# A change to a kernel

A Trainium2 kernel in raw Bass. Each change is traced through the code before it is run; then its result is given, and at the end why.

## The inputs

From the reference program:

~~~python
D_MODEL = 1024
BATCH = 1
SEQ = 256
DEPTH = 2
N_EVEN = (DEPTH + 1) // 2
N_ODD = DEPTH // 2
EPS = 1e-6
ROPE_THETA = 10000.0
Q_BLOCK = 128
GDN_HEADS = 4
GDN_DK = 128
GDN_DV = 128
GDN_CONV = 4
GDN_CHUNK = 64
GDN_QK = GDN_HEADS * GDN_DK
GDN_V = GDN_HEADS * GDN_DV
GDN_CONV_CH = 2 * GDN_QK + GDN_V
MOBA_HEADS = 4
MOBA_DH = 128
MOBA_BLOCK = 256
MOBA_TOPK = 3
MOBA_W = MOBA_HEADS * MOBA_DH
HY_SIZES = (GDN_CONV_CH, GDN_V, GDN_HEADS, GDN_HEADS, MOBA_W, MOBA_W, MOBA_W)
HY_IN = sum(HY_SIZES)
HY_SPLITS = tuple(int(i) for i in np.cumsum(HY_SIZES)[:-1])
HY_OUT = GDN_V + MOBA_W
MLA_HEADS = 8
MLA_Q_RANK = 512
MLA_KV_RANK = 256
MLA_NOPE = 128
MLA_ROPE = 64
MLA_V = 128
MLA_IN = MLA_Q_RANK + MLA_KV_RANK + MLA_ROPE
PEER_HEADS = 8
PEER_NKEYS = 128
PEER_EXPERTS = PEER_NKEYS * PEER_NKEYS
PEER_DKEY = 256
PEER_TOPK = 16
PEER_TOK_CHUNK = 128
GRID_W = 64
HEAD_DIM = 64
ATT_Q_HEADS = 8
ATT_KV_HEADS = 2
ATT_Q_W = ATT_Q_HEADS * HEAD_DIM
HY_WIDTH = 512
HY_ORDER = 2
def setup_inputs(seed=0):
    out = dict(first_inputs(seed))
    for name, value in second_inputs(seed + 1).items():
        if name != "x":
            out[name + "_2"] = value
    return out
def setup_inputs(seed=0):
    import zlib
    import numpy as np
    out = dict(_drawn_inputs(seed))
    spreads = {}
    factors = {'norm_mix': 4.912,
     'norm_ffn': 3.372,
     'gdn_o_norm': 6.533,
     'mla_q_norm': 8.0,
     'mla_kv_norm': 8.0,
     'ln_mix_2': 3.016,
     'attn_qnorm_2': 8.0,
     'attn_knorm_2': 8.0,
     'hy_b1_2': 5.589,
     'hy_b2_2': 4.136,
     'hy_b3_2': 3.303,
     'hy_freq_2': 8.0,
     'gla_b_lr_2': 2.879,
     'gla_onorm_2': 6.891,
     'ln_x_2': 8.0,
     'ln_mem_2': 8.0,
     'x_qnorm_2': 8.0,
     'x_knorm_2': 8.0,
     'ln_mlp_2': 3.728}
    for name, (base, spread) in spreads.items():
        noise = np.random.default_rng([zlib.crc32(name.encode()), seed]).standard_normal(out[name].shape)
        drawn = base * np.exp(spread * noise) if base else spread * noise
        out[name] = jnp.asarray(drawn.astype(out[name].dtype))
    for name, factor in factors.items():
        out[name] = (out[name] * factor).astype(out[name].dtype)
    return out
~~~

## The kernel

This version passes the check below. Parts that the changes do not touch are left out, as marked.

~~~python
from contextlib import ExitStack
import concourse.bass as bass
from concourse import mybir
import numpy as np
F32 = mybir.dt.float32
F32R = mybir.dt.float32r
I32 = mybir.dt.int32
U32 = mybir.dt.uint32
ALU = mybir.AluOpType
ACT = mybir.ActivationFunctionType
AX = mybir.AxisListType.X
P = 128
# ... lines 13 to 23 left out
PEER_H, PEER_K, NKEY = 8, 16, 128
# ... lines 25 to 29 left out
GRP = 4
# ... lines 31 to 103 left out
def two_blocks(nc, a, upto=99):
    ctx = ExitStack()
    with ctx:
        S = Signals(nc, ctx)
# ... lines 108 to 114 left out
        with nc.sbuf_tensor("big", [P, NKEY * T], F32) as big:
# ... lines 116 to 163 left out
        TE, VE, SE, GE, SP = nc.tensor, nc.vector, nc.scalar, nc.gpsimd, nc.sync
# ... lines 165 to 186 left out
        before = {}
# ... lines 188 to 333 left out
        def split_high():
# ... lines 335 to 341 left out
            SE.activation(high_part(p, w), w, ACT.Copy).then_inc(S["w_high"], 1)
# ... lines 343 to 349 left out
        def split_x_act(src, x_high, ready=None, per=2):
            for c in range(0, src.shape[1], 2):
                if ready:
                    SE.wait_ge(S[ready], S.nth(SE, ready, per))
                SE.activation(x_high[:, c:c + 2, :], src[:, c:c + 2, :], ACT.Copy).then_inc(S["x_high"], 1)
# ... lines 355 to 376 left out
        def evict_act(dst, func=ACT.Copy, frees="act_freed", scale=1.0, n=1):
# ... lines 378 to 706 left out
        def mod_sp():
            mod = a["mod_w"][0].rearrange("(c p) n -> p c n", p=P)
            SP.wait_ge(S["roots_ready"], 2)
            for p in range(HMOD):
                if p >= 2:
                    SP.wait_ge(S["mod_sum"], p - 1)
                seg = 2 + p // DC
                SP.dma_start(mod_late_in[p % 2], mod[:, p % DC, seg * D:(seg + 1) * D])\
                    .then_inc(S[f"mod_in_{p % 2}"], 16)
        def mod_cols_pe(seg):
            TE.wait_ge(S["mod_sum"], DC * (seg + 1))
            b = acquire("act")
            for j in range(DC):
                m = mm(ps[:, b, j:j + 1], mod_late[seg % 2][:, j * P:(j + 1) * P], C["ones"][:, 0:1],
# ... lines 721 to 723 left out
        def mod_pieces_dve(lo, hi):
            for p in range(lo, hi):
                seg, c = p // DC, p % DC
                total, part = mod_late[seg % 2], mod_late_in[p % 2]
                VE.wait_ge(S[f"mod_in_{p % 2}"], 16 * (p // 2 + 1))
                if c == 0:
                    if seg >= 2:
                        VE.wait_ge(S["mod_part"], EARLY + seg - 1)
# ... lines 732 to 736 left out
        def mod_cols_act(seg):
            c = 16 + DC * seg
            SE.activation(modv[:, c:c + DC], take("act")[:, 0:DC], ACT.Copy).then_inc(S["mod_part"], 1)
# ... lines 740 to 1044 left out
        def hybrid_act():
# ... lines 1046 to 1057 left out
            def qkv_in(i):
                t = take("act").rearrange("p (c n) -> p c n", n=T)
                SE.activation(z.pad[:, 2 * i:2 * i + 2, 4:260], t, ACT.Copy).then_inc(S["act_step"], 1)
                SE.wait_ge(S["act_step"], S.nth(SE, "act_step"))
                for u in range(2):
                    signal = "qkv_out" if u else "act_step"
                    SE.activation(z.conv[:, 2 * i + u, :], t[:, u, :], ACT.Copy,
# ... lines 1065 to 1120 left out
            for r in range(ROUNDS):
                k = 2 if r == ROUNDS - 1 else 4
                got = [take("act") for _ in range(k)]
                for j, t in enumerate(got):
                    SE.activation(g4((z.N, z.NT)[j // 2], j % 2), t.rearrange("p (c n) -> p c n", c=4),
                        ACT.Copy).then_inc(S["powers"], 1)
# ... lines 1127 to 1473 left out
            def latent_norm(lat, n, gain):
                norm_dve()
                for c in range(n):
                    signal = "latent_ready" if c == n - 1 else "dve_step"
                    VE.scalar_tensor_tensor(out=lat[:, c, :], in0=lat[:, c, :], scalar=V[gain][:, c:c + 1],
                        in1=z.rs[:, 0, :], op0=ALU.mult, op1=ALU.mult).then_inc(S[signal], 1)
                    VE.wait_ge(S[signal], S.nth(VE, signal))
            latent_norm(z.ckv, 2, "kv_norm")
            split_x_dve(z.ckv, z.ckv_low, z.ckv_high)
            split_low()
            split_low()
            latent_norm(z.cq, 4, "q_norm")
            split_x_dve(z.cq, z.cq_low, z.cq_high)
            VE.wait_ge(S["tables"], S.nth(VE, "tables", 2))
            VE.wait_ge(S["kr_in"], S.nth(VE, "kr_in"))
            rotate_dve(z.kr, 1, z.cos, z.sin, z.tmp, "dve_step")
            split_low()
            split_low()
            VE.wait_ge(S["qr_in"], S.nth(VE, "qr_in", 2))
            rotate_dve(z.qr, 4, z.cos, z.sin, z.tmp, "q_rotated")
            split_low()
            def out(i):
                VE.tensor_copy(h[:, i, :], take("dve")[:, 0:T]).then_inc(S["o_out"], 1)
                VE.wait_ge(S["o_out"], S.nth(VE, "o_out"))
            def between(i):
                if i in (1, 3):
                    split_low()
            attention_dve(MLA_H, z.p, causal, 192 ** -0.5, z.st, out, between)
            split_x_dve(h, h_low, z.h_high)
            for b in range(4):
                if b < 2:
                    split_low()
                gated_bank(b, mod_cols(1, 2))
            x_complete()
        def peer_places():
            z, r = Z(), Scratch(False)
            z.sq, z.rs = r.mat(8), r.mat(1)
            z.q = r.mat(HP)
            tail = [PEER_TAIL * T]
            def late(n):
                v = big[:, tail[0]:tail[0] + n]
                tail[0] += n
                return v
            g16 = lambda v: v.rearrange("p (g k) -> p g k", k=16)
            z.sc = late(TM * HP * NKEY).rearrange("p (m g n) -> p m g n", m=TM, g=HP)
            z.cand = late(PEER_H * T).rearrange("p (g n) -> p g n", g=PEER_H)
            z.eq = late(PEER_H * T).rearrange("p (g k a) -> p g k a", g=PEER_H, a=16)
            z.s, z.i = g16(late(HP * 16)), g16(late(HP * 16))
            z.iu = g16(late(HP * 16).bitcast(U32))
            z.top, z.pa, z.pb = (g16(late(PEER_H * 16)) for _ in range(3))
            z.pu, z.pv = (g16(late(PEER_H * 16).bitcast(U32)) for _ in range(2))
            assert tail[0] <= NKEY * T
            at = AFTER_EXPERTS
            z.chosen = []
            for _ in range(TM):
                z.chosen.append([g16(uvr[:, at + 128 * k:at + 128 * (k + 1)]) for k in range(3)])
                at += 384
            z.gates = [z.chosen[t][2] for t in range(TM)]
            z.sum = uvr[:, at:at + 8]
            z.by_token = uvr[:, at + 8:at + 8 + 3 * T].rearrange("p (w t) -> p w t", w=3)
            assert at + 8 + 3 * T <= UV_RING * UV_W
            return z
        PEER_TAIL = 88
        EXPERTS, HIGHS, PRODUCTS, HOTS, TILES = 5, 3, 4, 2, 3
        AFTER_EXPERTS = 6 * D
        zp = peer_places()
        chunks = big[:].rearrange("p (j t) -> p j t", t=T)
        by_token = zp.by_token
        NG = T // GRP
        EXPED, TURNED, GATED = 48, 52, 56
        h_kept = slice(256, 256 + DC * T)
        h_high = consts_r[:, h_kept]
        h_low_all = ht_r[:]
        parts_of = lambda v: v.rearrange("p (c n) -> p c n", n=T)
        hot_pair = [hot[:, k * 1024:(k + 1) * 1024].rearrange("p (w t n) -> p w t n", w=2, n=P) for k in range(HOTS)]
        prod_high = [hot_r[:, k * T:(k + 1) * T] for k in range(PRODUCTS)]
        prod_low = [hot_r[:, 1024 + k * T:1024 + (k + 1) * T] for k in range(PRODUCTS)]
        sums = hot[:].rearrange("p (b n) -> p b n", n=512)
        sum_banks = (4, 6, 5, 7)
        experts_high = [high_r[:, 0:D], high_r[:, D:2 * D], uvr_r[:, EXPERTS * D:(EXPERTS + 1) * D]]
# ... lines 1554 to 1559 stand in the diff
            return uvr[:, e % EXPERTS * D:(e % EXPERTS + 1) * D]
        def expert_low(e):
            return uvr_r[:, e % EXPERTS * D:(e % EXPERTS + 1) * D]
        def expert_high(e):
            return experts_high[e % HIGHS]
        def expert_in(L, e):
            s = e % EXPERTS
            per_layer = len(range(s, 2 * NKEY, EXPERTS))
            return S[f"expert_in_{s}"], 16 * (per_layer * L + e // EXPERTS + 1)
        def three_passes(out, w_high, w_low, x_high, x_low, start, stop, **kw):
            mm(out, w_high, x_high, start=start, stop=False, **kw)
            mm(out, w_high, x_low, start=False, stop=False, **kw)
            return mm(out, w_low, x_high, start=False, stop=stop, **kw)
        NE = 2 * NKEY
        NASIDE = NKEY - GATED
        u_base = {}
        def peer_pe(L):
            z = zp
            block_norm_pe(z.sq)
            split_linear("peer_q", parts_of(h_high), h_low, DC, HP * P, "act", "peer_q_in", first="x_split")
            i_, w = next_weight("sub_keys")
            TE.wait_ge(S["peer_q_in"], expected["peer_q_in"])
            for t in range(TM):
                for g0 in range(0, HP, 4):
                    b = acquire("act")
                    for g in range(g0, g0 + 4):
                        m = mm(ps[:, b, (g - g0) * P:(g - g0 + 1) * P], z.q[:, g, t * P:(t + 1) * P], w[:, g, :],
                               start=True, stop=True)
                    m.then_inc(S["tile_for_act"], 1)
                    frees(b, "key_scores")
            last_use(i_, ("key_scores", expected["key_scores"]))
            for b in range(8):
                if b in freed_by:
                    TE.wait_ge(S[freed_by[b][0]], freed_by[b][1])
            base = u_base[L] = acquired["act"]
            def products(j):
                TE.wait_ge(S["expert_split"], NE * L + j + 1)
                if j >= 4:
                    TE.wait_ge(S["gelu_taken"], NKEY * L + j - 3)
                w_low, w_high = expert_low(j), expert_high(j)
                for c in range(DC):
                    e, t = slice(c * P, (c + 1) * P), slice(c * T, (c + 1) * T)
                    m = three_passes(ps[:, (base + j) % 4, 0:T], w_high[:, e], w_low[:, e], h_high[:, t],
                                     h_low_all[:, t], start=(c == 0), stop=(c == DC - 1))
                m.then_inc(S["tile_for_act"], 1)
            def gates(n):
                TE.wait_ge(S["hot_ready"], NG * L + n + 1)
                if n >= TILES:
                    TE.wait_ge(S["gates_out"], NG * L + n - TILES + 1)
                for t in range(GRP):
                    m = mm(ps[:, 4 + n % TILES, t * P:(t + 1) * P], hot_pair[n % HOTS][:, 0, t, :],
                           hot_pair[n % HOTS][:, 1, t, :], start=True, stop=True)
                m.then_inc(S["gate_tile"], 1)
            for j in range(TURNED):
                products(j)
            TE.wait_ge(S["chosen"], L + 1)
            for t in range(TM):
                for k, v in enumerate(z.chosen[t]):
                    m = TE.transpose(ps[:, 4 + t, k * P:(k + 1) * P], v.rearrange("p g k -> p (g k)"), C["ident"])
                m.then_inc(S["tile_for_dve"], 1)
            acquired["dve"] += TM
            for j in range(TURNED, GATED):
                products(j)
            TE.wait_ge(S["chosen_turned"], TM * (L + 1))
            for n in range(NG):
                products(GATED + n)
                gates(n)
            for j in range(GATED + NG, NKEY):
# ... lines 1628 to 1634 stand in the diff
                TE.wait_ge(S["product_split"], NKEY * L + m_ + 1)
                p_high, p_low = prod_high[m_ % PRODUCTS], prod_low[m_ % PRODUCTS]
                for t in range(TM):
                    tok = slice(t * P, (t + 1) * P)
                    for n in range(2):
                        f, out = slice(n * 512, (n + 1) * 512), ps[:, 4 + 2 * t + n, :]
                        mm(out, p_high[:, tok], expert_high(e)[:, f], start=False, stop=False, skip_group_check=True)
                        mm(out, p_high[:, tok], expert_low(e)[:, f], start=False, stop=False, skip_group_check=True)
                        m = mm(out, p_low[:, tok], expert_high(e)[:, f], start=False, stop=False, skip_group_check=True)
# ... lines 1644 to 1651 stand in the diff
                               C["ones"][:, 0:1], start=True, stop=True)
                    m.then_inc(S["mod_cols"], 1)
            for n in range(2):
                TE.wait_ge(S["sums_left"], 2 * L + n + 1)
                TE.wait_ge(S["sums_right"], 2 * L + n + 1)
                for k in range(2):
                    b = 4 + 2 * k + n
                    for c in range(2):
                        for t in range(TM):
                            m = TE.transpose(ps[:, b, c * T + t * P:c * T + (t + 1) * P],
                                             sums[:, 2 * t + n, (2 * k + c) * P:(2 * k + c + 1) * P], C["ident"])
                    m.then_inc(S["tile_for_dve"], 1)
            acquired["dve"] += 4
            for b in range(4):
                freed_by[b] = ("gelu_taken", NKEY * (L + 1))
                freed_by[sum_banks[b]] = ("sums_read", 4 * L + b + 1)
            if L == 0:
                freed_by[0] = ("mod_read", 1)
        def peer_act(L):
            z = zp
            block_norm_act(z.sq, z.rs, "residual_in", split_high)
            split_shifted_act(parts_of(h_high), mod_cols(L, 3))
            split_high()
            for i, dst in enumerate(pairs(z.q)):
                evict_act([dst], frees="peer_q_in")
                if i + 2 < HP // 2:
                    split_high()
            def weight_high(e):
                SE.wait_ge(*expert_in(L, e))
                if e >= NKEY + HIGHS:
                    SE.wait_ge(S["experts_used"], NKEY * L + e - HIGHS - NKEY + 1)
                SE.activation(expert_high(e), expert(e), ACT.Copy).then_inc(S["expert_high"], 1)
            weight_high(0)
            weight_high(1)
            evict_act([z.sc[:, t, g:g + 4, :] for t in range(TM) for g in range(0, HP, 4)], frees="key_scores", n=8)
            weight_high(2)
            base = taken["act"]
            def activations(j):
                SE.wait_ge(S["tile_for_act"], base + j + 1)
                t = ps[:, (base + j) % 4, :]
                if j < GATED:
                    SE.activation(chunks[:, j, :], t[:, 0:T], ACT.Gelu).then_inc(S["gelu_taken"], 1)
                else:
                    SE.activation(t[:, T:2 * T], t[:, 0:T], ACT.Gelu).then_inc(S["gelu_aside"], 1)
            def scale_hot(n):
                SE.wait_ge(S["hot_raw"], NG * L + n + 1)
                for t in range(GRP):
# ... lines 1699 to 1708 stand in the diff
                if j == EXPED:
                    SE.wait_ge(S["top_shifted"], S.nth(SE, "top_shifted"))
                    for t in range(TM):
                        SE.activation(z.gates[t], z.gates[t], ACT.Exp).then_inc(S["top_exp"], 1)
# ... lines 1713 to 1726 stand in the diff
        def top16(vals, val16, idx16, n):
            for r in range(2):
                o = slice(8 * r, 8 * r + 8)
                for g in range(n):
                    VE.max(val16[:, g, o], vals[:, g, :]).then_inc(S["dve_step"], 1)
                VE.wait_ge(S["dve_step"], S.nth(VE, "dve_step", n))
                for g in range(n):
                    VE.max_index(idx16[:, g, o], val16[:, g, o], vals[:, g, :]).then_inc(S["dve_step"], 1)
                VE.wait_ge(S["dve_step"], S.nth(VE, "dve_step", n))
                if r == 0:
                    for g in range(n):
                        VE.match_replace(vals[:, g, :], val16[:, g, o], vals[:, g, :], LOW).then_inc(S["dve_step"], 1)
                    VE.wait_ge(S["dve_step"], S.nth(VE, "dve_step", n))
        def peer_dve(L):
            z = zp
            split_low()
            shifted_norm_dve(z.rs, mod_cols(L, 4), mod_cols(L, 3), h_low, parts_of(h_high))
            for _ in range(HP // 2 - 1):
                split_low()
            VE.tensor_copy(small[:, 1:2], small[:, 0:1]).then_inc(S["expert_ring_free"], 1)
            VE.wait_ge(S["expert_ring_free"], S.nth(VE, "expert_ring_free"))
            VE.tensor_copy(iota_ps, C["iota"]).then_inc(S["dve_step"], 1)
            VE.wait_ge(S["dve_step"], S.nth(VE, "dve_step"))
            iota16 = iota_ps[:, 0:16].unsqueeze(1).unsqueeze(1).to_broadcast([P, PEER_H, 16, 16])
            s2 = z.s.rearrange("p (g w) k -> p g w k", w=2)
            i2 = z.i.rearrange("p (g w) k -> p g w k", w=2)
            full = [P, PEER_H, 16, 16]
            VE.wait_ge(S["peer_q_in"], S.nth(VE, "peer_q_in", HP // 2))
            for t in range(TM):
                VE.wait_ge(S["key_scores"], S.nth(VE, "key_scores", 4))
                e1, e2, gate = z.chosen[t]
                top16(z.sc[:, t], z.s, z.iu, HP)
                VE.tensor_copy(z.i, z.iu).then_inc(S["dve_step"], 1)
                VE.wait_ge(S["dve_step"], S.nth(VE, "dve_step"))
                VE.tensor_tensor(z.cand.rearrange("p g (a b) -> p g a b", a=16),
                    s2[:, :, 0, :].unsqueeze(3).to_broadcast(full), s2[:, :, 1,
                    :].unsqueeze(2).to_broadcast(full), ALU.add).then_inc(S["dve_step"], 1)
                VE.wait_ge(S["dve_step"], S.nth(VE, "dve_step"))
                top16(z.cand, z.top, z.pu, PEER_H)
                VE.tensor_scalar(z.pv, z.pu, 4, None, ALU.logical_shift_right).then_inc(S["dve_step"], 1)
                VE.wait_ge(S["dve_step"], S.nth(VE, "dve_step"))
                VE.tensor_scalar(z.pu, z.pu, 15, None, ALU.bitwise_and).then_inc(S["dve_step"], 1)
                VE.wait_ge(S["dve_step"], S.nth(VE, "dve_step"))
                VE.tensor_copy(z.pa, z.pv).then_inc(S["dve_step"], 1)
                VE.wait_ge(S["dve_step"], S.nth(VE, "dve_step"))
                VE.tensor_copy(z.pb, z.pu).then_inc(S["dve_step"], 1)
                VE.wait_ge(S["dve_step"], S.nth(VE, "dve_step"))
                for which, pos, dst in ((0, z.pa, e1), (1, z.pb, e2)):
                    VE.tensor_tensor(z.eq, iota16, pos.unsqueeze(3).to_broadcast(full),
                        ALU.is_equal).then_inc(S["dve_step"], 1)
                    VE.wait_ge(S["dve_step"], S.nth(VE, "dve_step"))
                    VE.tensor_tensor(z.eq, z.eq, i2[:, :, which, :].unsqueeze(2).to_broadcast(full),
                        ALU.mult).then_inc(S["dve_step"], 1)
                    VE.wait_ge(S["dve_step"], S.nth(VE, "dve_step"))
                    VE.tensor_reduce(dst, z.eq, AX, ALU.add).then_inc(S["dve_step"], 1)
                    VE.wait_ge(S["dve_step"], S.nth(VE, "dve_step"))
                signal = "top_shifted" if t == TM - 1 else "dve_step"
                VE.tensor_tensor(gate, z.top, z.top[:, :, 0:1].to_broadcast([P, PEER_H, 16]),
                    ALU.subtract).then_inc(S[signal], 1)
                VE.wait_ge(S[signal], S.nth(VE, signal))
            VE.memset(chunks[:, PEER_TAIL:NKEY, :], 1.0).then_inc(S["dve_step"], 1)
            VE.wait_ge(S["dve_step"], S.nth(VE, "dve_step"))
            VE.wait_ge(S["top_exp"], S.nth(VE, "top_exp", TM))
            for t in range(TM):
                VE.tensor_reduce(z.sum, z.gates[t], AX, ALU.add).then_inc(S["dve_step"], 1)
                VE.wait_ge(S["dve_step"], S.nth(VE, "dve_step"))
                VE.reciprocal(z.sum, z.sum).then_inc(S["dve_step"], 1)
                VE.wait_ge(S["dve_step"], S.nth(VE, "dve_step"))
                signal = "chosen" if t == TM - 1 else "dve_step"
                VE.tensor_tensor(z.gates[t], z.gates[t], lastdim(z.sum, 16), ALU.mult).then_inc(S[signal], 1)
                VE.wait_ge(S[signal], S.nth(VE, signal))
            for t in range(TM):
                taken["dve"] += 1
                VE.wait_ge(S["tile_for_dve"], taken["dve"])
                v = ps[:, 4 + t, 0:3 * P].rearrange("p (w t) -> p w t", w=3)
                VE.tensor_copy(by_token[:, :, t * P:(t + 1) * P], v).then_inc(S["chosen_turned"], 1)
                VE.wait_ge(S["chosen_turned"], S.nth(VE, "chosen_turned"))
            iota4 = iota_ps.unsqueeze(1).unsqueeze(1).to_broadcast([P, 2, GRP, P])
            base = u_base[L]
            def one_hots(n):
                if n >= HOTS:
                    VE.wait_ge(S["gate_tile"], NG * L + n - HOTS + 1)
                keys = by_token[:, 0:2, n * GRP:(n + 1) * GRP]
                VE.tensor_tensor(hot_pair[n % HOTS], iota4, keys.unsqueeze(3).to_broadcast([P, 2, GRP, P]),
                                 ALU.is_equal).then_inc(S["hot_raw"], 1)
            def apply_gates(n):
                VE.wait_ge(S["gate_tile"], NG * L + n + 1)
                d = chunks[:, :, n * GRP:(n + 1) * GRP]
                VE.tensor_tensor(d, ps[:, 4 + n % TILES, :].rearrange("p (t j) -> p j t", t=GRP), d, ALU.mult)\
                    .then_inc(S["gates_out"], 1)
                VE.wait_ge(S["gates_out"], NG * L + n + 1)
            def apply_gelu(j):
                VE.wait_ge(S["gelu_aside"], NASIDE * L + j - GATED + 1)
                VE.tensor_tensor(chunks[:, j, :], ps[:, (base + j) % 4, T:2 * T], chunks[:, j, :], ALU.mult)\
                    .then_inc(S["gelu_taken"], 1)
                VE.wait_ge(S["gelu_taken"], NKEY * L + j + 1)
            VE.wait_ge(S["ones_set"], (PEER_TAIL - GATED) * (L + 1))
            for n in range(HOTS):
                one_hots(n)
            for n in range(NG):
                apply_gelu(GATED + n)
                apply_gates(n)
                if n + HOTS < NG:
                    one_hots(n + HOTS)
            for b in range(4):
# ... lines 1832 to 1839 stand in the diff
                VE.tensor_tensor(expert_low(e), expert(e), expert_high(e).bitcast(F32), ALU.subtract)\
                    .then_inc(S["expert_split"], 1)
# ... lines 1842 to 1851 stand in the diff
                    if c == 0:
                        if seg >= 2:
                            VE.wait_ge(S["mod_cols"], seg - 1)
                        VE.tensor_scalar(total, piece_, condv[:, c:c + 1], None, ALU.mult).then_inc(S["mod_sum"], 1)
                    else:
                        VE.scalar_tensor_tensor(out=total, in0=piece_, scalar=condv[:, c:c + 1], in1=total,
                            op0=ALU.mult, op1=ALU.add).then_inc(S["mod_sum"], 1)
                    VE.wait_ge(S["mod_sum"], HMOD + p + 1)
            VE.wait_ge(S["experts_used"], NKEY * (L + 1))
            for n in range(2):
                VE.tensor_copy(sums[:, 2 + n, :], ps[:, 6 + n, :]).then_inc(S["sums_right"], 1)
            g2 = mod_cols(L, 5)
            if L == 0:
                VE.wait_ge(S["mod_cols"], 7)
                VE.tensor_tensor(g2, ps[:, 0, 48:56], V["mod_b"][:, 40:48], ALU.add).then_inc(S["dve_step"], 1)
                VE.wait_ge(S["dve_step"], S.nth(VE, "dve_step"))
            for c in range(DC):
                signal = "sums_read" if c % 2 else "dve_step"
                if c % 2 == 0:
                    taken["dve"] += 1
                    VE.wait_ge(S["tile_for_dve"], taken["dve"])
                VE.scalar_tensor_tensor(out=x[:, c, :], in0=ps[:, sum_banks[c // 2], (c % 2) * T:(c % 2 + 1) * T],
                    scalar=g2[:, c:c + 1], in1=x[:, c, :], op0=ALU.mult, op1=ALU.add).then_inc(S[signal], 1)
                VE.wait_ge(S[signal], S.nth(VE, signal))
            VE.wait_ge(S["consts_back"], 16 * (L + 1))
            VE.tensor_copy(small[:, 1:2], small[:, 0:1]).then_inc(S["x_new"], 1)
            VE.wait_ge(S["x_new"], S.nth(VE, "x_new"))
        def peer_sp(L):
            uv = a["peer_uv"][L].rearrange("j p n -> p j n")
            mod = [a["mod_w"][k].rearrange("(c p) n -> p c n", p=P) for k in range(2)]
            SP.wait_ge(S["expert_ring_free"], S.nth(SP, "expert_ring_free"))
            def mod_in(p):
                if p >= 2:
                    SP.wait_ge(S["mod_sum"], HMOD + p - 1)
                k, seg = (1, p // DC) if p < 6 * DC else (0, 5)
                SP.dma_start(mod_piece[p % 2], mod[k][:, p % DC, seg * D:(seg + 1) * D])\
                    .then_inc(S[f"mod_in_{p % 2}"], 16)
            for e in range(NE):
                j = e - EXPERTS
                if 0 <= j < NKEY:
                    SP.wait_ge(S["tile_for_act"], u_base[L] + j + 1)
                elif j >= NKEY:
                    SP.wait_ge(S["experts_used"], NKEY * L + j - NKEY + 1)
                src = uv[:, e, 0:D] if e < NKEY else uv[:, e - NKEY, D:2 * D]
                SP.dma_start(expert(e), src).then_inc(expert_in(L, e)[0], 16)
                if e == NKEY + EXPERTS - 1:
                    SP.wait_ge(S["gates_out"], NG * (L + 1))
                    SP.wait_ge(S["gelu_taken"], NKEY * (L + 1))
                    SP.dma_start(consts[:, h_kept], a["consts"][:, h_kept]).then_inc(S["consts_back"], 16)
# ... lines 1901 to 1907 stand in the diff
        def peer_pool(L):
            for j in range(NKEY):
                GE.wait_ge(S["expert_high"], NE * L + j + 1)
                GE.tensor_tensor(expert_low(j), expert(j), expert_high(j).bitcast(F32), ALU.subtract)\
                    .then_inc(S["expert_split"], 1)
        def close_pe():
            net_pe(0, 0)
            net_pe(0, 1)
            block_norm_pe(zm.sq)
        def close_act():
            for c in range(0, DC, 2):
                SE.wait_ge(S["sums_read"], S.nth(SE, "sums_read"))
                SE.activation(zm.sq[:, c:c + 2, :], x[:, c:c + 2, :], ACT.Square).then_inc(S["squares"], 1)
                SE.wait_ge(S["squares"], S.nth(SE, "squares"))
            SE.wait_ge(S["x_new"], S.nth(SE, "x_new"))
            net_act(0, 0)
            net_act(0, 1)
            logs_and_exps()
            roots_act(zm.rs, 1, D)
        def close_dve():
            net_dve(0, 0)
            net_dve(0, 1)
            block_norm_dve(zm.rs, V["final_norm"], out=x, name="dve_step")
            VE.tensor_copy(small[:, 1:2], small[:, 0:1]).then_inc(S["x_new"], 1)
            VE.wait_ge(S["x_new"], S.nth(VE, "x_new"))
        def tables_sp():
            SP.wait_ge(S["experts_used"], NKEY * DEPTH)
            SP.dma_start(hyc, a["hyena_tables"]).then_inc(S["tables_in"], 16)
        def inputs_sp():
            for dst, src in ((x, a["xT"].rearrange("(c p) n -> p c n", p=P)), (consts[:], a["consts"]),
                             (pos_in, a["positions"].partition_broadcast(P)),
                             (zh.al[:, 0:4], a["gdn_a_log"].partition_broadcast(P)),
                             (zh.al[:, 4:8], a["gdn_dt_bias"].partition_broadcast(P))):
                SP.dma_start(dst, src).then_inc(S["inputs_in"], 16)
        def windows_sp():
            SP.wait_ge(S["mix_split"], 4)
            SP.dma_start(hyc[:, 2048:4096], a["hyena_tables"][:, 2048:4096]).then_inc(S["tables_in"], 16)
        hyc = uvr[:, 0:4096]
        h_fwd = hyc[:, 0:1024].rearrange("p (m n) -> p m n", m=TM)
        h_inv = hyc[:, 1024:2048].rearrange("p (k t) -> p k t", k=4)
        h_win = hyc[:, 2048:3072].rearrange("p (m n) -> p m n", m=TM)
        h_winb = hyc[:, 3072:4096].rearrange("p (m n) -> p m n", m=TM)
        def second_places():
            z, r = Z(), Scratch(True)
            r.more = 6144
            z.sq, z.rs6 = r.mat(8), r.mat(6)
            z.rs = z.rs6[:, 0:4, :]
            after_norm = (r.at, r.more)
            z.ya, z.yb, z.yc = r.mat(4), r.mat(4), r.mat(4)
            after_y = (r.at, r.more)
            z.F = r.get(4096).rearrange("p (o w k n) -> p o w k n", o=2, w=2, k=2)
            z.sinv = r.get(8)
            after_f = (r.at, r.more)
            back = lambda to: rewind(r, to)
            z.h1, z.h2, z.ang, z.turns, z.net = (uvr[:, 6144 + T * k:6144 + T * (k + 1)] for k in range(5))
            z.P, z.Q, z.A = (r.get(2048).rearrange("p (m o n) -> p m o n", m=TM, o=2) for _ in range(3))
            halves = lambda v: [v[:, 0:512], v[:, 512:1024]]
            row = lambda m: big[:, SCR + after_norm[0] + 1024 * m:SCR + after_norm[0] + 1024 * m + 1024]
            z.fb, z.mags = [halves(row(0)), halves(row(1))], [halves(row(2)), halves(r.get(1024))]
            at = lambda lo, n: big[:, SCR + lo:SCR + lo + n]
            parts = lambda v: v.rearrange("p (c n) -> p c n", n=T)
            tokens = lambda v: v.rearrange("p (m n) -> p m n", m=TM)
            base = after_f[0]
            z.q, z.k = parts(at(base, 1024)), parts(at(base + 1024, 512))
            z.v = tokens(at(base + 1536, 256))
            z.p = [parts(at(base + 1792 + 512 * i, 512)) for i in range(2)]
            z.pt = [parts(at(base + 2816 + 512 * i, 512)) for i in range(2)]
            z.st, z.tmp = at(base + 3840, 8), parts(at(base + 3848, 512))
            pad_at = base + 4360
            z.pad = at(pad_at, 12 * 258).rearrange("p (c n) -> p c n", n=258)
            u_at = pad_at + 12 * 258
            z.u0, z.u12 = parts(at(u_at, 1024)), parts(uvr[:, 6144:8192])
            z.u = [z.u0[:, c, :] for c in range(4)] + [z.u12[:, c, :] for c in range(8)]
            z.go = parts(at(u_at + 1024, 1024))
            assert u_at + 2048 <= SCR_N
            z.gq, z.gv = parts(at(0, 1024)), tokens(at(1024, 1024))
            rs_at = DC * T
            z.lr = at(rs_at, T)
            z.aT = [at(rs_at + T, 1024).rearrange("p (g n) -> p g n", g=8)]
            z.e = z.aT[0].rearrange("p (m g) n -> p m (g n)", m=TM)
            z.t2 = z.rs6[:, 4:6, :]
            z.ut = tokens(at(base, 1024))
            z.U = at(base + 1024, 2048).rearrange("p (w k n) -> p w k n", w=2, k=2)
            z.Y = at(pad_at, 2048).rearrange("p (w k n) -> p w k n", w=2, k=2)
            z.t1 = z.ut
            z.lg = tokens(at(base + 3072, 1024))
            z.aT.append(z.lg.rearrange("p m (g n) -> p (m g) n", n=P))
            z.eb = [parts(at(base + 512 * d, 512)) for d in range(2)]
# ... lines 1996 to 2323 left out
        def mixers_act(L):
# ... lines 2325 to 2343 left out
            def between(i):
# ... lines 2345 to 2352 left out
                else:
                    SE.wait_ge(S["lr_ones"], S.nth(SE, "lr_ones"))
                    t = take("act")
                    SE.activation(z.lr[0:16, :], t[0:16, 0:T], ACT.Copy).then_inc(S["act_step"], 1)
                    SE.wait_ge(S["act_step"], S.nth(SE, "act_step"))
                    SE.activation(z.lr[32:48, :], t[32:48, 0:T], ACT.Copy).then_inc(S["lr_in"], 1)
# ... lines 2359 to 2418 left out
            for j in range(4):
                SE.wait_ge(S["mixed"], S.nth(SE, "mixed"))
                pair = slice(2 * j, 2 * j + 2)
                SE.activation(z.mix_high[:, pair, :], z.mix[:, pair, :], ACT.Copy).then_inc(S["mix_high"], 1)
# ... lines 2423 to 2735 left out
        def mlp_act(L):
# ... lines 2737 to 2740 left out
            for p in range(2, 2 * NF + 2):
# ... lines 2742 to 2745 left out
                if p - 2 < NF:
# ... lines 2747 to 2754 left out
                    SE.activation(z.act_high[:, 2 * i:2 * i + 2, :], z.act[i % 2], ACT.Copy).then_inc(S["act_high"],
# ... lines 2756 to 2802 left out
        for L in range(DEPTH):
# ... lines 2804 to 2936 left out
~~~

## The check

Each version is built for the chip and then run in the instruction-level simulator with its race detector on. The run must end, and the outputs must be finite and agree with the reference within bounds. A version can fail by a data race, a semaphore race, a deadlock, NaN or inf, wrong values, a read of memory that it has not written, or a refusal by the build. The simulator fills memory that was never written with NaN and refuses most reads of bytes that still belong to an earlier tile.

## Change 1, to the kernel above

~~~diff
--- before.py
+++ after.py
@@ -1554,6 +1554,8 @@
         iota_ps = ps[:, 7, 0:P]
         NMOD = 7 * DC
         SEG = 16
+        MOD_LAG = 4
+        AHEAD = 4
         mod_piece = [uvr[:, AFTER_EXPERTS + s * D:AFTER_EXPERTS + (s + 1) * D] for s in range(2)]
         mod_sum = [ht[:, s * D:(s + 1) * D] for s in range(2)]
         def expert(e):
@@ -1628,7 +1630,6 @@
                 products(j)
             acquired["act"] += NKEY
             TE.wait_ge(S["sums_cleared"], L + 1)
-            TE.wait_ge(S["gelu_taken"], NKEY * (L + 1))
             def outputs(m_):
                 e = NKEY + m_
                 TE.wait_ge(S["expert_split"], NE * L + e + 1)
@@ -1644,8 +1645,8 @@
                 m.then_inc(S["experts_used"], 1)
             for m_ in range(NKEY):
                 outputs(m_)
-                if L == 0 and m_ % SEG == SEG - 1 and m_ < 7 * SEG:
-                    seg = m_ // SEG
+                if L == 0 and m_ >= MOD_LAG and (m_ - MOD_LAG) % SEG == SEG - 1 and m_ - MOD_LAG < 7 * SEG:
+                    seg = (m_ - MOD_LAG) // SEG
                     TE.wait_ge(S["mod_sum"], HMOD + DC * (seg + 1))
                     for n in range(8):
                         m = mm(ps[:, 0, 8 * seg + n:8 * seg + n + 1], mod_sum[seg % 2][:, n * P:(n + 1) * P],
@@ -1699,10 +1700,18 @@
                     v = hot_pair[n % HOTS][:, 1, t, :]
                     m = SE.activation(v, v, ACT.Copy, scale=by_token[:, 2, n * GRP + t:n * GRP + t + 1])
                 m.then_inc(S["hot_ready"], 1)
+            def product_high(m_):
+                if m_ >= PRODUCTS:
+                    SE.wait_ge(S["experts_used"], NKEY * L + m_ - PRODUCTS + 1)
+                SE.activation(prod_high[m_ % PRODUCTS], chunks[:, m_, :], ACT.Copy).then_inc(S["product_high"], 1)
             ones = C["ones"].unsqueeze(1).to_broadcast([P, TM, P])
             for j in range(NKEY):
                 activations(j)
                 weight_high(j + HIGHS)
+                if j >= NKEY - AHEAD:
+                    if j == NKEY - AHEAD:
+                        SE.wait_ge(S["gates_out"], NG * (L + 1))
+                    product_high(j - NKEY + AHEAD)
                 if j < PEER_TAIL - GATED:
                     SE.activation(chunks[:, GATED + j, :].rearrange("p (m n) -> p m n", m=TM), ones, ACT.Copy)\
                         .then_inc(S["ones_set"], 1)
@@ -1713,14 +1722,12 @@
                 if 0 <= j + 1 - GATED < NG:
                     scale_hot(j + 1 - GATED)
             taken["act"] += NKEY
-            SE.wait_ge(S["gates_out"], NG * (L + 1))
             logs_and_exps()
-            for m_ in range(NKEY):
-                if m_ >= HIGHS:
-                    weight_high(NKEY + m_)
-                if m_ >= PRODUCTS:
-                    SE.wait_ge(S["experts_used"], NKEY * L + m_ - PRODUCTS + 1)
-                SE.activation(prod_high[m_ % PRODUCTS], chunks[:, m_, :], ACT.Copy).then_inc(S["product_high"], 1)
+            SE.wait_ge(S["gelu_taken"], NKEY * (L + 1))
+            for m_ in range(HIGHS, NKEY):
+                weight_high(NKEY + m_)
+                if m_ >= AHEAD:
+                    product_high(m_)
             SE.wait_ge(S["experts_used"], NKEY * (L + 1))
             for n in range(2):
                 SE.activation(sums[:, n, :], ps[:, 4 + n, :], ACT.Copy).then_inc(S["sums_left"], 1)
@@ -1832,8 +1839,6 @@
                 signal = "sums_cleared" if b == 3 else "dve_step"
                 VE.memset(ps[:, 4 + b, :], 0.0).then_inc(S[signal], 1)
                 VE.wait_ge(S[signal], S.nth(VE, signal))
-            for j in range(GATED + NG, NKEY):
-                apply_gelu(j)
             def v_low(m_):
                 e = NKEY + m_
                 VE.wait_ge(S["expert_high"], NE * L + e + 1)
@@ -1842,10 +1847,14 @@
                 VE.wait_ge(S["product_high"], NKEY * L + m_ + 1)
                 VE.tensor_tensor(prod_low[m_ % PRODUCTS], chunks[:, m_, :], prod_high[m_ % PRODUCTS].bitcast(F32),
                                  ALU.subtract).then_inc(S["product_split"], 1)
-            for m_ in range(NKEY):
+            for j in range(GATED + NG, NKEY):
+                apply_gelu(j)
+                if j >= NKEY - HIGHS:
+                    v_low(j - NKEY + HIGHS)
+            for m_ in range(HIGHS, NKEY):
                 v_low(m_)
-                if L == 0 and m_ % 2 == 0 and m_ < 2 * NMOD:
-                    p = m_ // 2
+                if L == 0 and m_ >= MOD_LAG and m_ % 2 == 0 and m_ - MOD_LAG < 2 * NMOD:
+                    p = (m_ - MOD_LAG) // 2
                     seg, c = p // DC, p % DC
                     total, piece_ = mod_sum[seg % 2], mod_piece[p % 2]
                     VE.wait_ge(S[f"mod_in_{p % 2}"], 16 * ((HMOD + p) // 2 + 1))
@@ -1901,7 +1910,7 @@
                     if L == 0:
                         mod_in(0)
                         mod_in(1)
-                m_ = e - NKEY - EXPERTS
+                m_ = e - NKEY - EXPERTS - MOD_LAG
                 if L == 0 and m_ >= 0 and m_ % 2 == 0 and m_ // 2 + 2 < NMOD:
                     mod_in(m_ // 2 + 2)
             SP.wait_ge(S["product_split"], NKEY * L + 3 * RING_W // T)
~~~

### Trace

1. Hunks in order.
   - Constants `MOD_LAG = 4` and `AHEAD = 4`.
   - PE: the wait on `gelu_taken` before `outputs` goes.
   - PE: the modulation columns in bank 0 move four trips later.
   - ACT: new `product_high(m_)` (writes `prod_high` in `hot_r`, reads `chunks`, increments `product_high`). Trips 0 to 3 are called inside the activation loop from j = 124, behind a `gates_out` wait.
   - ACT: the tail loop becomes `range(HIGHS, NKEY)`, behind a wait on `gelu_taken`.
   - VE: `apply_gelu(120..127)` moves below `v_low`, with `v_low(0..2)` interleaved. The modulation pieces lag by 4.
   - SP: the index for `mod_in` lags by 4.

2. Sizes: T = 256, NG = 64, GATED = 56, so GATED + NG = 120 and the last `apply_gelu` calls are j = 120..127. `expert_high` has 3 slots, `expert` and `expert_low` have 5, and `prod_high` and `prod_low` have 4 each. NE = 256.

3. Does `prod_high` overwrite live one-hots? `prod_high[0..3]` is `hot_r` columns 0..1023, the columns of `hot_pair[0]`; `prod_low` covers 1024..2047, those of `hot_pair[1]`. At j = 124 ACT waits `gates_out` >= 64(L+1). `apply_gates(63)` waits `gate_tile` for n = 63, so PE has read both pairs. The last `scale_hot` is at j = 118 on ACT itself. This closes. `chunks[0..3]` are final there too: the Gelu writes for j < 56 precede the last gate, and `gates_out` is complete.

4. Can the interleaving deadlock? VE at j = 125 runs `apply_gelu(125)`, then `v_low(0)`, which needs `expert_high` 129 and `product_high` 1 (layer 0).
   - ACT gives `product_high` 1 at j = 124 and `weight_high(128)` at j = 125, after `activations(125)`. products(125) needs `gelu_taken` >= 122, which `apply_gelu(121)` supplies.
   - `v_low(1)` after `apply_gelu(126)` needs `expert_high` 130 (ACT j = 126) and `product_high` 2 (j = 125). products(126) needs `gelu_taken` 123.
   - `v_low(2)` needs `expert_high` 131 (ACT j = 127) and `product_high` 3 (j = 126). products(127) needs `gelu_taken` 124.
   - Expert 128 arrives once SP sees `tile_for_act` 124.
   
   Each is reached without the later one, so there is no cycle.

5. ACT tail: it waits `gelu_taken` 128, which VE reaches at `apply_gelu(127)`, before `v_low(2)`. Then `weight_high(131)` waits `experts_used` 1, and outputs(0) needs `v_low(0)` only. `product_high(4)` waits `experts_used` 1. Trip m_ = 3 correctly runs only `weight_high(131)`, since product 3 was made at j = 127. `product_high` counts 0..127 once each.

6. Who increments `expert_split`? Pool does for experts 0..127:
   `GE.tensor_tensor(expert_low(j), expert(j), expert_high(j).bitcast(F32), ALU.subtract)` with `.then_inc(S["expert_split"], 1)`.
   VE does for experts 128..255 in `v_low`. The readers are PE: `TE.wait_ge(S["expert_split"], NE * L + j + 1)` in `products`, and `NE * L + e + 1` in `outputs`. A count stands for an expert only if all of Pool's 128 increments precede VE's first.

7. Before the change, `v_low(0)` followed `apply_gelu(127)`. That waits `gelu_aside` for 127, hence products(127), hence `expert_split` 128, hence Pool finished. The order held.

8. Does it hold after the change? VE's subtract in `v_low(0)` follows:
   - `apply_gelu(125)`: `gelu_aside` for 125, so products(125), so `expert_split` >= 126. Pool has finished experts 0..125.
   - `expert_high` >= 129: ACT wrote high parts 0..128, with `weight_high(126)` issued at j = 123 and `weight_high(127)` at j = 124. These let Pool start 126 and 127; they do not show that it finished. Slot 128 % 3 = 2 was expert 125's, so no wait on Pool's 126 is implied.
   - Expert 128's load waited on `tile_for_act` for product 123 only.
   
   `weight_high` contains no wait on `expert_split`, and the `product_high` wait stands after VE's first subtract. So nothing orders Pool's increments for 126 and 127 before VE's for 128.

9. Consequence in numbers, layer 0. With Pool through expert 125, `expert_split` = 126. PE waits at products(126) for 127. Either Pool's subtract of expert 126 or VE's subtract of expert 128 makes it 127. In the second case PE reads `expert_low(126)`, ring slot 1, while Pool may still be writing it. Likewise the wait for 128 at products(127) can be met by Pool's 126 plus VE's 128, without Pool's 127. The Trainium skill's overview says engines run in parallel and synchronize only through semaphores, so Pool being started earlier gives no order.

10. Could Pool normally be first? It starts expert 126 two ACT trips earlier, so values may well come out right on a usual timeline. The wait can still be met by different increments, whatever the timing. Layer 1 repeats it with base 256.

11. Remaining places, PE. Dropping the `gelu_taken` wait lets outputs(0) write banks 4..7 while VE and ACT use banks 0..3, which are different banks. `sums_cleared` still covers the memsets. The bank 0 columns first appear at m_ = 19, behind `mod_sum` HMOD + 8. VE reaches that at m_ = 18, after every `apply_gelu`, so bank 0 is free.

12. `mod_sum` lies in `ht`, which `h_low_all` also names. VE's first write is at m_ = 4, after `apply_gelu(127)`, so all products are done. The last piece p = 55 is at m_ = 114 and PE's last column group at m_ = 115. The segment wait at p = 16 (m_ = 36) needs `mod_cols` 1 from PE trip 19. These close.

13. SP: `mod_in(p)` is issued at e = 2p + 133 and waits for piece p − 2, done by VE at m_ = 2p. p = 55 falls at e = 243, below 256. VE wants piece p at m_ = 2p + 4, while SP at that e needs only `experts_used` 2p + 1. No cycle. The `consts` reload still waits `gelu_taken` 128(L+1).

14. Weighing. The buffers and the lag arithmetic close. The fault is `v_low(0)` moved ahead of `apply_gelu(126)` and `apply_gelu(127)`: two engines increment `expert_split` unordered while PE waits on the counts between. The ambiguous wait is present on every schedule. The overlapping access to `expert_low(126)` is its consequence, on some schedules only. The forecast is a semaphore race on `expert_split`, met at products(126) of the first layer.

Verdict before the run: it fails with a semaphore race (chance of passing: 6 in 100).

### Result

The version failed with a semaphore race.

~~~text
SemaphoreRace: DVE (I-32000) increments semaphore 142:expert_split from 128 to 129 and is not ordered after PE (I-5611)'s wait for it >= 127, which can be met by Pool (I-30146) (incremented it to 127) and also by this update: on hardware the wait may pass after either.
~~~

## Trying a fix

Step 8 found this fault: DVE's 128-to-129 increment of `expert_split` is `v_low(0)`'s, PE's wait for 127 is `products(126)`'s, and Pool's counted increment is expert 126's. The repair tried here orders all 128 Pool increments of a layer before `v_low(0)`, after `apply_gelu(125)`.

~~~diff
--- before.py
+++ after.py
@@ -1851,4 +1851,6 @@
                 apply_gelu(j)
                 if j >= NKEY - HIGHS:
+                    if j == NKEY - HIGHS:
+                        VE.wait_ge(S["expert_split"], NE * L + NKEY)
                     v_low(j - NKEY + HIGHS)
             for m_ in range(HIGHS, NKEY):
~~~

VE's first increment now follows the 128 increments that PE's waits for 127 and 128 count, so it is safe even if PE passes later. The new risk is deadlock. Pool's expert 127 needs `weight_high(127)`, issued at ACT trip 124 before the `gates_out` wait; products(124) needs only `gelu_taken` 121, from `apply_gelu(120)`. VE has passed both by j = 125. The later buffers and lagged pieces appear to close; a hidden fault remains possible. Chance of passing: 88 in 100.

The patched version passed the check.

The passing run confirms that the extra wait removes the reported race and that the check finds no deadlock; the patched version was not run on a chip. It cures the fault by making DVE wait for all of Pool's subtracts. It gives up the overlap of `v_low(0)` with Pool's subtracts for 126 and 127. "products(124) needs only `gelu_taken` 121" is false: it also waits for `expert_split` 125 in layer 0.

## Why change 1 failed

An increment that a wait did not count is safe when it is ordered after that wait or after the increments the wait counted. Before the change, every `apply_gelu`, through 127, preceded `v_low(0)`, so products(127) had already waited for Pool's last count of the layer.

A chip could be harmed: the overview page of the Trainium skill says that engines run in parallel and synchronize only through semaphores, and `expert_low(126)` names the same columns of `uvr_r` as `expert(126)` does of `uvr`. The definitions of both are left out; if they are views of one tensor, as the names suggest, an early PE read could take unsplit weights. That outcome was not run.

The trace in hindsight. Step 8 decided it, and step 9 named the very wait in the message, with DVE's increment for expert 128 as the rival. The message fits step 10's remark that Pool would normally be first: in that run Pool's increment came before DVE's.

Three statements off the deciding path need mending. Step 4's `tile_for_act` 124 leaves out the base: SP waits for `u_base[L] + 124`. Step 5's claim that outputs(0) needs `v_low(0)` only is false: PE also waits for `sums_cleared`, and its wait for `expert_split` 129 in layer 0 counts Pool's 128 increments too. Step 13's e = 2p + 133 holds from p = 2; `mod_in(0)` and `mod_in(1)` are issued at e = 132. The pass of the patched version raises no objection to the lag and buffer placements of steps 3 to 5 and 11 to 13 in the simulator.

To carry over. When a change moves one engine's increment of a shared semaphore ahead of another engine's work, check each wait that the moved increment could help to meet without having been counted for it: the increment must be ordered after that wait or after the increments that the wait counted, not merely after the event that let the other engine start.
